# A change to a kernel

A Trainium2 kernel in Tile for eight cores. Each change is traced through the code before it is run; then its result is given, and at the end why.

## The inputs

From the reference program:

~~~python
D_MODEL = 2048
BATCH = 1
SEQ = 256
DEPTH = 2
CHUNK = 64
N_MIXERS = 2
HEAD_DIM = 64
N_HEADS = D_MODEL // HEAD_DIM
D_DECAY_LORA = max(32, int(round(1.8 * D_MODEL ** 0.5 / 32)) * 32)
D_AAA_LORA = max(32, int(round(1.8 * D_MODEL ** 0.5 / 32)) * 32)
D_GATE_LORA = max(32, int(round(0.6 * D_MODEL ** 0.8 / 32)) * 32)
D_FF = -(-8 * D_MODEL // (3 * 256)) * 256
Q_BLOCK = 128
RMS_EPS = 1e-6
GN_EPS = 64e-5
kernel_name = "rwkv7_fox_interleaved_hybrid"
_drawn_inputs = setup_float32
def setup_float32(seed: int = 0) -> dict:
    key = jax.random.key(0)
    ks = iter(jax.random.split(key, 40))
    D, H, N = D_MODEL, N_HEADS, HEAD_DIM
    nA = (DEPTH + N_MIXERS - 1) // N_MIXERS
    nB = DEPTH // N_MIXERS
    f32 = jnp.float32
    def nrm(shape, fan_in, scale=1.0):
        return scale * fan_in ** -0.5 * jax.random.normal(next(ks), shape, f32)
    def gain(shape):
        return 1.0 + 0.02 * jax.random.normal(next(ks), shape, f32)
    def unif(shape, lo, hi):
        return jax.random.uniform(next(ks), shape, f32, lo, hi)
    def small(shape, scale):
        return scale * jax.random.normal(next(ks), shape, f32)
    return {
        "x": jax.random.normal(next(ks), (BATCH, SEQ, D), f32),
        "a_norm_g": gain((nA, D)),
        "a_mix": unif((nA, 6, D), 0.0, 1.0),
        "a_w_rkv": nrm((nA, 3, D, D), D),
        "a_w0": unif((nA, D), -6.5, -1.5),
        "a_w1": nrm((nA, D, D_DECAY_LORA), D),
        "a_w2": nrm((nA, D_DECAY_LORA, D), D_DECAY_LORA, 0.5),
        "a_a0": small((nA, D), 0.1),
        "a_a1": nrm((nA, D, D_AAA_LORA), D),
        "a_a2": nrm((nA, D_AAA_LORA, D), D_AAA_LORA, 0.5),
        "a_g1": nrm((nA, D, D_GATE_LORA), D),
        "a_g2": nrm((nA, D_GATE_LORA, D), D_GATE_LORA),
        "a_k_k": 0.85 + small((nA, D), 0.05),
        "a_k_a": 1.0 + small((nA, D), 0.05),
        "a_r_k": small((nA, H, N), 0.1),
        "a_lnx_g": gain((nA, D)),
        "a_lnx_b": small((nA, D), 0.02),
        "a_w_o": nrm((nA, D, D), D),
        "b_norm_g": gain((nB, D)),
        "b_w_in": nrm((nB, D, 4 * D + 3 * H), D),
        "b_b_f": unif((nB, H), 1.0, 5.0),
        "b_qn_g": gain((nB, N)),
        "b_kn_g": gain((nB, N)),
        "b_on_g": gain((nB, D)),
        "b_w_o": nrm((nB, D, D), D),
        "f_norm_g": gain((DEPTH, D)),
        "f_w_gu": nrm((DEPTH, D, 2 * D_FF), D),
        "f_w_d": nrm((DEPTH, D_FF, D), D_FF),
        "final_g": gain((D,)),
    }
def setup_float32(seed=0):
    import zlib
    import numpy as np
    out = dict(_drawn_inputs(seed))
    spreads = {}
    factors = {'a_w1': 4.608,
     'a_w2': 4.52,
     'a_lnx_g': 4.463,
     'a_lnx_b': 2.922,
     'b_norm_g': 4.427,
     'b_qn_g': 8.0,
     'b_kn_g': 8.0,
     'b_on_g': 6.878,
     'f_norm_g': 2.859,
     'final_g': 2.737}
    for name, (base, spread) in spreads.items():
        noise = np.random.default_rng([zlib.crc32(name.encode()), seed]).standard_normal(out[name].shape)
        drawn = base * np.exp(spread * noise) if base else spread * noise
        out[name] = __import__('jax').numpy.asarray(drawn.astype(out[name].dtype))
    for name, factor in factors.items():
        out[name] = (out[name] * factor).astype(out[name].dtype)
    return out
def setup_inputs():
    return {k: jnp.asarray(v).astype(jnp.bfloat16) for k, v in setup_float32(0).items()}
~~~

## The kernel

This version passes the check below. Parts that the changes do not touch are left out, as marked.

~~~python
import math
import numpy as np
import ml_dtypes
import concourse.bass as bass
from concourse import mybir
F32 = mybir.dt.float32
F32R = mybir.dt.float32r
F16 = mybir.dt.float16
BF16 = mybir.dt.bfloat16
A = mybir.AluOpType
AF = mybir.ActivationFunctionType
AX = mybir.AxisListType
KAPPA = 0.5 * math.exp(-0.5)
EIGHT = ("core_a", "core_b", "hbm")
def input_shard_spec():
    e = EIGHT
    col = (None, e)
    return {
# ... lines 19 to 28 left out
        "a_w_o": (None, e, None),
# ... lines 30 to 70 left out
(I_TRI, I_SH, I_E, I_BO, I_ST, I_IN, I_P16T, I_O16, I_O32, I_P16, I_NEG, I_ONE) = range(12)
def kernel(tc, ins, outs):
    nc = tc.nc
    V, S, P, T = nc.vector, nc.scalar, nc.gpsimd, nc.tensor
    out = outs[0]
    x = ins["x"]
    f = lambda ap: ap.bitcast(F32)
    GROUPS = [list(range(8))]
    early_np, packed, cols_np, sel_np = _tables()
    c_early = nc.inline_tensor(early_np, name="c_early")
    c_packed = nc.inline_tensor(packed, name="c_packed")
    c_cols = nc.inline_tensor(cols_np, name="c_cols")
    c_sel = nc.inline_tensor(sel_np, name="c_sel")
    import contextlib
    es = contextlib.ExitStack()
    cst = es.enter_context(tc.sbuf_pool(name="cst", bufs=1))
    wring = es.enter_context(tc.sbuf_pool(name="wring", bufs=12))
# ... lines 88 to 101 stand in the diff
    gB = xin.tile([128, 2048], BF16, name="gB")
    cea = cst.tile([128, 3, 128], BF16, name="cea")
    mix96 = xin.tile([96, 128], BF16, name="mix96")
    lw = xin.tile([128, 16, 56], BF16, name="lw")
    w2a = cst.tile([97, 512], BF16, name="w2a")
    prm = cst.tile([128, 5, 256], BF16, name="prm")
    ccol = cst.tile([128, 8], F32, name="ccol")
    D(out=xt[0][:, 0:1024], in_=x[0, 0:128, 0:1024])
    S.dma_start(out=xt[0][:, 1024:2048], in_=x[0, 0:128, 1024:2048])
    for q in range(2):
        S.dma_start(out=gB[:, 1024 * q:1024 * q + 1024], in_=ins["a_norm_g"][0, 1024 * q:1024 * q + 1024].partition_broadcast(128))
    D(out=cea[:].rearrange("p a b -> p (a b)"), in_=c_early[:, :])
    D(out=mix96[:], in_=ins["a_mix"][0].rearrange("a (k c) -> (a k) c", c=128))
    D(out=xt[1][:], in_=x[0, 128:256, :])
    for nm, c0, n in (("a_w1", 0, 12), ("a_a1", 12, 12), ("a_g1", 24, 32)):
        D(out=lw[:, :, c0:c0 + n], in_=ins[nm][0].rearrange("(k p) c -> p k c", p=128))
    P.dma_start(out=ccol[:], in_=c_cols[:, :])
    P.dma_start(out=w2a[0:96, 0:256], in_=ins["a_w2"][0])
    P.dma_start(out=w2a[0:96, 256:512], in_=ins["a_a2"][0])
    P.dma_start(out=w2a[96:97, 0:256], in_=ins["a_w0"][0:1, :])
    P.dma_start(out=w2a[96:97, 256:512], in_=ins["a_a0"][0:1, :])
    for i, ap in enumerate([ins["a_k_k"][0, :], ins["a_k_a"][0, :]]):
        P.dma_start(out=prm[:, i, :], in_=ap.partition_broadcast(128))
# ... lines 125 to 127 left out
    gate = [None]
    def after(d, ins_):
        tc.add_manual_dep(d.ins, ins_.ins.name, mybir.DependencyInfo(mybir.DependencyClass.Sync, mybir.DependencyReason.DATA),
                          reason="let an exchange go first")
    def wload(parts, W=3):
        t_ = ring[0].tile([128, 2048], BF16, name="w")
        for dst, src in parts(t_):
            d = nc.sync.dma_start(out=dst, in_=src)
            if len(w_dmas) >= W:
                tc.add_manual_dep(d.ins, w_dmas[-W].ins.name,
                                  mybir.DependencyInfo(mybir.DependencyClass.Sync, mybir.DependencyReason.DATA),
                                  reason="bound the weight loads in flight")
            if gate[0] is not None:
                after(d, gate[0])
                gate[0] = None
            w_dmas.append(d)
        return t_
    def wload_cols(src2d, kh, c0, n, W=3):
        view = src2d.rearrange("(k p) c -> p k c", p=128)[:, 8 * kh:8 * kh + 8, c0 if isinstance(c0, slice) else bass.ds(c0, n)]
        t_ = wload(lambda t_: [(t_[:, 0:8 * n].rearrange("p (k c) -> p k c", k=8), view)], W=W)
        return t_[:, 0:8 * n].rearrange("p (k c) -> p k c", k=8)
# ... lines 149 to 157 left out
    cf = cst.tile([128, 4, 128], F32, name="cf")
    idh = cst.tile([128, 128], F16, name="idh")
    indr = cst.tile([128, 4], F32R, name="indr")
    selh = cst.tile([8, 512], F16, name="selh")
    kah = cst.tile([128, 256], F32, name="kah")
# ... lines 163 to 169 left out
    for hf in range(2):
        V.memset(lorT[hf][96:97, 0:2, :], 1.0)
    def consts1():
        V.tensor_copy(idh[:], cea[:, 0, :])
# ... lines 174 to 177 left out
    def consts2():
        mv = mixT[:].rearrange("p (a k) -> p a k", a=6)
        for a0, c0, n in ((3, 0, 12), (4, 12, 12), (5, 24, 32)):
            P.tensor_tensor(lws[:, :, c0:c0 + n], lw[:, :, c0:c0 + n], mv[:, a0, :].unsqueeze(2).broadcast_to([128, 16, n]), A.mult)
    def consts3():
        P.tensor_copy(cr[:, 0:2, :], cea[:, 1:3, :])
        P.tensor_copy(cf[:, 2, :], cea[:, 0, :])
    def consts4():
        P.tensor_copy(cr[:, 2:4, :], cpk[:, I_SH:I_E + 1, :])
        P.tensor_copy(cf[:, 0, :], cpk[:, I_TRI, :])
        P.tensor_copy(cf[:, 1, :], cpk[:, I_BO, :])
        P.tensor_copy(cf[:, 3, :], cpk[:, I_ONE, :])
        P.tensor_copy(indr[:], ccol[:, 4:8])
        P.tensor_scalar(kah[:], prm[:, 1, :], 0.5, 0.0, A.mult, A.add)
    def params2():
        D(out=cpk[:].rearrange("p a b -> p (a b)"), in_=c_packed[:, :])
        D(out=g2[:], in_=ins["a_g2"][0].rearrange("(k p) c -> p k c", p=128))
    def params2b():
        for i, ap in enumerate([ins["a_r_k"][0].rearrange("h n -> (h n)"), ins["a_lnx_g"][0, :], ins["a_lnx_b"][0, :]]):
            D(out=prm[:, 2 + i, :], in_=ap.partition_broadcast(128))
        for hf in range(2):
            D(out=xres[hf][:], in_=x[0, bass.ds(pid * 16 + 128 * hf, 16), :].rearrange("t (g c) -> (t g) c", g=8))
        for i, ap in enumerate([ins["f_norm_g"][0, :], ins["b_norm_g"][0, :], ins["f_norm_g"][1, :], ins["final_g"][:]]):
            src = ap.rearrange("(g c) -> g c", g=8)
            D(out=gw[:, i, :], in_=bass.AP(tensor=src.tensor, offset=src.offset, ap=[[0, 16], [256, 8], [1, 256]]))
    def params3():
        D(out=selb[:], in_=c_sel[:, :])
        D(out=fxp[:, 0, :], in_=ins["b_qn_g"][0, :].partition_broadcast(128))
        D(out=fxp[:, 1, :], in_=ins["b_kn_g"][0, :].partition_broadcast(128))
        D(out=onb[:], in_=ins["b_on_g"][0, :].partition_broadcast(128))
        D(out=bfb[:], in_=ins["b_b_f"][0, :].partition_broadcast(128))
# ... lines 209 to 213 left out
    def bc(ap, n):
        return ap.unsqueeze(2).broadcast_to([ap.shape[0], ap.shape[1], n])
    def h4(ap, n=64):
        return ap.rearrange("p (h n) -> p h n", n=n)
    def rsqrt(dst, src, n):
        P.tensor_tensor(dst, src, mhalf[:, 0:n], A.pow)
# ... lines 220 to 230 left out
    def norm_sq(hf):
        junk = xin.tile([128, 2048], F16, name="junk")
        ss2 = xin.tile([128, 2], F32, name=f"ssx{hf}")
        for q in range(2):
            sl = slice(1024 * q, 1024 * q + 1024)
            S.activation(junk[:, sl], xt[hf][:, sl], AF.Square, accum_out=ss2[:, q:q + 1])
        stat[hf]["ss2"] = ss2
    def norm_g(hf):
        xg = xin.tile([128, 2048], F16, name=f"xg{hf}")
        for q in range(2):
            sl = slice(1024 * q, 1024 * q + 1024)
            V.tensor_tensor(xg[:, sl], xt[hf][:, sl], gB[:, sl], A.mult)
        stat[hf]["xg"] = xg
    def norm_rs(hf):
        ss2 = stat[hf]["ss2"]
        ss = wk.tile([128, 1], F32, name="ss")
        V.tensor_tensor(ss[:], ss2[:, 0:1], ss2[:, 1:2], A.add)
# ... lines 248 to 256 stand in the diff
        for q in range(4):
            p = pacc([128, 4, 128])
            for k in range(4):
                T.matmul(p[:, k, :], xg[:, 512 * q + 128 * k:512 * q + 128 * k + 128], dg[:], start=True, stop=True)
            (V.tensor_copy if q % 2 and hf == 0 else S.copy)(hT[:, 4 * q:4 * q + 4, t0:t0 + 128], p[:])
    def shift(hf):
        t0 = 128 * hf
        for q in range(2):
            sl = slice(8 * q, 8 * q + 8)
            V.tensor_tensor(xx[:, sl, t0:t0 + 128], hT[:, sl, t0 + 1:t0 + 129], hT[:, sl, t0 + 2:t0 + 130], A.subtract)
    xm = [None] * 3
    def mix_tiles():
        for j in (1, 2, 0):
            xm[j] = [wring.tile([128, 2048], F16, name="w")[:].rearrange("p (k t) -> p k t", k=8) for _ in range(2)]
    def xmv(j, hf, k):
        return xm[j][k // 8][:, k % 8, 128 * hf:128 * hf + 128]
    def mix_add(j, hf):
        t0 = 128 * hf
# ... lines 275 to 282 stand in the diff
            S.activation(xm[2][k // 8][:, k % 8, :], xx[:, k, :], AF.Copy, scale=mixT[:, 32 + k:33 + k])
    def mix_r(k0, k1):
        for k in range(k0, k1):
            P.tensor_scalar(xm[0][k // 8][:, k % 8, :], xx[:, k, :], mixT[:, k:k + 1], 0.0, A.mult, A.add)
    lp = [None, None]
    lsg = [None, None]
    def lora_h(hf):
        lp[hf] = psm(hf, [128, 512])
        for k in range(16):
            T.matmul(lp[hf][:, 0:56], hview(hf, k), lw[:, k, :], start=(k == 0), stop=False)
    def lora_x(hf):
        for k in range(16):
            T.matmul(lp[hf][:, 0:56], xx[:, k, 128 * hf:128 * hf + 128], lws[:, k, :], start=False, stop=(k == 15))
    def lora_send(hf):
        cc = cc_holder["cc"]
        p = lp[hf]
        ls = wk.tile([128, 56], F16, name="ls")
        th = wk.tile([128, 32], F32, name="lth")
        S.activation(ls[:, 0:12], p[:, 0:12], AF.Tanh)
        S.activation(th[:], p[:, 24:56], AF.Tanh, scale=0.5)
        V.tensor_copy(ls[:, 12:24], p[:, 12:24])
        lsg[hf] = V.tensor_scalar(ls[:, 24:56], th[:], 0.5, 0.5, A.mult, A.add)
        s_ = nsem()
        cc.remote_dma_broadcast_einops(lab[hf][:], ls[:], remote_sem=s_, repeat="R p f -> S p R f")
        cc.wait_inc(s_, 16, acquire=[lab[hf][:]])
    st = [dict(), dict()]
    acc3 = [None] * 3
    def proj(j, hf, wr, split=False):
        if acc3[j] is None:
            acc3[j] = pacc([128, 512])
        dst = acc3[j][:, 256 * hf:256 * hf + 256]
        st[hf]["rkv"[j]] = dst
        if split:
            for k in range(16):
                T.matmul(dst, hview(hf, k), wr[j][k // 8][:, k % 8, :], start=(k == 0), stop=False)
                if k % 4 == 3:
                    yield
        for k in range(16):
            T.matmul(dst, xmv(j, hf, k), wr[j][k // 8][:, k % 8, :], start=(k == 0 and not split), stop=(k == 15))
            if k % 4 == 3:
                yield
    def mask(i, n):
        return cpk[:, i:i + 1, :].broadcast_to([128, n, 128])
    def lora2(hf, sc):
        d = st[hf]
        p = psm(hf, [128, 4, 256], F16)
        lc = wk.tile([128, 2, 8, 12], F16, name="lc")
        lg = wk.tile([128, 8, 32], F16, name="lgc")
        V.tensor_copy(lc[:], lab[hf][:, :, 0:24].rearrange("p r (j c) -> p j r c", j=2))
        P.tensor_copy(lg[:], lab[hf][:, :, 24:56])
        for q in range(2):
            T.transpose(p[0:96, q, 0:128], lc[:, q, :, :], idh[:])
        lt = lorT[hf]
        V.tensor_copy(lt[0:96, 0:2, :], p[0:96, 0:2, 0:128])
        yield
# ... lines 338 to 344 stand in the diff
        for q in range(2):
            T.transpose(p[:, 2 + q, 0:128], lg[:, 4 * q:4 * q + 4, :], idh[:])
        c = psm(hf, [128, 512])
# ... lines 348 to 356 stand in the diff
        d["e"] = e1, e2, e3
# ... lines 358 to 409 stand in the diff
        X, Xt, X2, X2t = mt("X"), mt("Xt"), mt("X2"), mt("X2t")
        At, Ta, Tb, Tm, W = mt("At"), mt("Ta"), mt("Tb"), mt("Tm"), mt("W")
        Ak, Rb, Rk = mt("Ak"), mt("Rb"), mt("Rk")
        d["At"], d["Ak"], d["Rb"], d["Rk"] = At, Ak, Rb, Rk
        G = [slice(0, 2), slice(2, 4)]
        def evac(dst, src, e):
            (V.tensor_copy if e else S.copy)(dst, src)
        def outer(l, lc_, r_, rc):
            ps = [psm(hf, [128, 2, 128]) for _ in range(2)]
            for q in range(2):
                for e in range(2):
                    o = 64 * e
                    T.matmul(ps[e][:, q, :], l[o:o + 64, q, lc_, :], r_[o:o + 64, q, rc, :], start=True, stop=True)
            return ps
        d["outer"], d["G"] = outer, G
        def grp(p_, e, lhs, rhs, extra=None):
            for i in (2 * e, 2 * e + 1):
                T.matmul(p_[:, i, :], lhs[:, i, :], rhs[:, i, :], start=True, stop=extra is None)
                if extra is not None:
                    T.matmul(p_[:, i, :], idh[:], extra[:, i, :], start=False, stop=True)
        id2 = idh[:].unsqueeze(1).broadcast_to([128, 2, 128])
# ... lines 431 to 516 stand in the diff
        if hf == 0:
            v32 = sct([128, 256], F32R, "v32")
# ... lines 519 to 549 stand in the diff
            yield
        pr = psm(hf, [128, 256])
        for h in range(4):
            sl = slice(64 * h, 64 * h + 64)
            if hf == 1:
                o = 64 * (h % 2)
                T.matmul(pr[:, sl], ar[:, h // 2, 0, :], S0bd[:, h // 2, o:o + 64], start=True, stop=False)
            T.matmul(pr[:, sl], d["Ak"][:, hx(h), :], v16[:, sl], start=(hf == 0), stop=True)
        R = sct([128, 256], F16, "R")
        S.copy(R[:], pr[:])
        yield
        pz = psm(hf, [128, 256])
        for h in range(4):
            sl = slice(64 * h, 64 * h + 64)
            T.matmul(pz[:, sl], T5[:, hx(h), :], R[:, sl], start=True, stop=True)
        U = sct([128, 256], F16, "U")
        S.copy(U[:], pz[:])
        yield
        pw = psm(hf, [128, 256])
        for h in range(4):
            sl = slice(64 * h, 64 * h + 64)
            T.matmul(pw[64:128, sl], At[0:64, hx(h), 64:128], U[0:64, sl], start=True, stop=True)
        Wz = sct([128, 256], F16, "Wz")
        S.copy(Wz[64:128, :], pw[64:128, :])
        yield
        pu = psm(hf, [128, 256])
        for h in range(4):
            sl = slice(64 * h, 64 * h + 64)
            T.matmul(pu[64:128, sl], T5[64:128, hx(h), 64:128], Wz[64:128, sl], start=True, stop=True)
        V.tensor_tensor(U[64:128, :], pu[64:128, :], U[64:128, :], A.add)
        yield
        py_ = psm(hf, [128, 256])
        for h in range(4):
            sl = slice(64 * h, 64 * h + 64)
            if hf == 1:
                o = 64 * (h % 2)
                T.matmul(py_[:, sl], ar[:, h // 2, 1, :], S0bd[:, h // 2, o:o + 64], start=True, stop=False)
# ... lines 587 to 593 stand in the diff
            pst = psm(hf, [128, 2, 128])
            for q in range(2):
# ... lines 596 to 602 stand in the diff
        lt = lorT[hf]
# ... lines 604 to 622 stand in the diff
        y_hold.append(yh)
        yield
    def state_in():
        pf = psm(1, [128, 2, 2])
        for q in range(2):
            sl = slice(128 * q, 128 * q + 128)
            T.matmul(pf[:, q, :], st[0]["th"][:, sl], indr[:, 0:2], start=True, stop=False)
            T.matmul(pf[:, q, :], st[1]["th"][:, sl], indr[:, 2:4], start=False, stop=True)
        fac = wk.tile([128, 2, 2], F32, name="fac")
        S.activation(fac[:], pf[:], AF.Exp, bias=ccol[:, 3:4], scale=-KAPPA)
        for q in range(2):
            for h2 in range(2):
                o = 64 * h2
                V.tensor_scalar(S0bd[o:o + 64, q, o:o + 64], st[0]["sraw"][o:o + 64, q, o:o + 64], fac[o:o + 64, q, 0:1], None, A.mult)
    def out_proj(hf, yh, wo):
        p = psm(hf, [128, 8, 128], F16)
        for q in range(2):
            T.transpose(p[:, q, :], yh[:, 128 * q:128 * q + 128], idh[:])
        yT = wk.tile([128, 2, 128], F16, name="yT")
        V.tensor_copy(yT[:], p[:, 0:2, :])
        for n in range(4):
            a = psm(hf, [128, 512])
            for q in range(2):
                T.matmul(a[:], yT[:, q, :], wo[q][:, 512 * n:512 * n + 512], start=(q == 0), stop=(q == 1))
            if n % 2:
                V.tensor_copy(par[hf][:, 512 * n:512 * n + 512], a[:])
            else:
                S.copy(par[hf][:, 512 * n:512 * n + 512], a[:])
# ... lines 651 to 659 left out
    def combine(hf, gi, on_pe):
        r = rsb[hf]
        xn = wk.tile([128, 256], F32, name=f"xn{hf}")
        if on_pe:
            ps1 = psm(hf, [128, 512])
            for R in range(8):
                T.matmul(ps1[:, 0:256], idh[:], r[:, R, :], start=(R == 0), stop=(R == 7))
            V.tensor_tensor(xn[:], ps1[:, 0:256], xres[hf][:], A.add)
        else:
            s1 = wk.tile([128, 4, 256], F32, name="s1", bufs=1)
            V.tensor_tensor(s1[:], r[:, 0:4, :], r[:, 4:8, :], A.add)
            V.tensor_tensor(s1[:, 0:2, :], s1[:, 0:2, :], s1[:, 2:4, :], A.add)
            V.tensor_tensor(s1[:, 0, :], s1[:, 0, :], s1[:, 1, :], A.add)
            V.tensor_tensor(xn[:], s1[:, 0, :], xres[hf][:], A.add)
        xres[hf] = xn
        sq = wk.tile([128, 256], F16, name="sqc")
        ss = wk.tile([128, 1], F32, name="ss")
        S.activation(sq[:], xn[:], AF.Square, accum_out=ss[:])
        xg = wk.tile([128, 256], F32, name="xgc")
        P.tensor_tensor(xg[:], xn[:], gw[:, gi, :], A.mult)
        yield
        p = psm(hf, [128, 512])
        T.matmul(p[:, 0:1], cf[:, 1, :], ss[:], start=True, stop=True)
        s2 = wk.tile([128, 1], F32, name="ss2")
        V.tensor_scalar(s2[:], p[:, 0:1], 1.0 / 2048, 1e-6, A.mult, A.add)
        rs = wk.tile([128, 1], F32, name="rs")
        rsqrt(rs[:], s2[:], 1)
        yield xg, rs
    def xchg(hf, gi, on_pe=False):
# ... lines 689 to 692 left out
        xg, rs = v_
        hh = wk.tile([128, 256], F16, name="hh")
        V.tensor_scalar(hh[:], xg[:], rs[:], None, A.mult)
# ... lines 696 to 709 left out
    def ffn(hf, wg, wu, acts):
        for b in range(3):
# ... lines 712 to 722 left out
            t_ = wk.tile([128, 2, 128], F32, name="tht")
# ... lines 724 to 740 left out
    def fox_proj(hf, wi, wsm, fx):
# ... lines 742 to 744 left out
        src = agb[hf][0][:].rearrange("p r (q g t) -> p q g r t", q=2, g=8)
# ... lines 746 to 789 left out
    def fox_post(hf, fx):
# ... lines 791 to 796 left out
        sq = fx.tile([128, 512], F32, name="sqf")
# ... lines 798 to 820 left out
        pt = psm(hf, [128, 8, 128], F16)
# ... lines 822 to 827 left out
    def fox_attn(hf, fx, hold):
# ... lines 829 to 846 left out
        for h2 in range(2):
            p = ps_[h2]
            nm = wk.tile([128, 2], F32, name="nm")
            V.tensor_reduce(nm[:], p[:].rearrange("p a b c -> p a (b c)"), AX.X, A.max, negate=True)
            for q in range(2):
                h = 2 * q + h2
                S.activation(pr[:, h, 0:nb, :], p[:, q, :, :], AF.Exp, bias=nm[:, q:q + 1], accum_out=rsum[:, h:h + 1])
        yield
        pt = psm(hf, [128, 4, 2, 128], F16)
        for h in range(4):
            for kb in range(nb):
                T.transpose(pt[:, h, kb, :], pr[:, h, kb, :], idh[:])
        V.tensor_copy(pTs[:, :, 0:nb, :], pt[:, :, 0:nb, :])
        yield
        po = psm(hf, [128, 256])
        for h in range(4):
            sl = slice(64 * h, 64 * h + 64)
            for kb in range(nb):
                T.matmul(po[:, sl], pTs[:, h, kb, :], st[kb]["vh"][:, sl], start=(kb == 0), stop=(kb == nb - 1))
# ... lines 866 to 868 left out
        V.tensor_tensor(h4(o[:]), h4(po[:]), bc(rl[:], 64), A.mult)
        sq = fx.tile([128, 256], F32, name="sqo")
        S.activation(sq[:], o[:], AF.Square)
        s4 = wk.tile([128, 4], F32, name="ss4")
        V.tensor_reduce(s4[:], h4(sq[:]), AX.X, A.add)
        V.tensor_scalar(s4[:], s4[:], 1.0 / 64, 1e-6, A.mult, A.add)
        r4 = wk.tile([128, 4], F32, name="rs4")
        rsqrt(r4[:], s4[:], 4)
        V.tensor_tensor(h4(o[:]), h4(o[:]), bc(r4[:], 64), A.mult)
# ... lines 878 to 881 left out
    def final(hf, on_pe=False):
# ... lines 883 to 886 left out
        xg, rs = v_
        ob = wk.tile([128, 256], BF16, name="ob")
        V.tensor_scalar(ob[:], xg[:], rs[:], None, A.mult)
# ... lines 890 to 895 left out
    def weave(main, side, pts):
        n = 0
        for _ in main:
            n += 1
            for _ in range(pts.count(n)):
                next(side, None)
        for _ in side:
            pass
    def drain(g):
        for _ in g:
            pass
    def load_gu(l):
        g_, u_ = [], []
        for c0, n in ((0, 256), (256, 256), (512, 192)):
            for lst, base in ((g_, 0), (u_, 5632)):
                lst.append([wload_cols(ins["f_w_gu"][l], kh, pid * 704 + (base + c0), n) for kh in range(2)])
        return g_, u_
    def load_wd(l):
        r = []
        for i in range(6):
            m = 128 if i < 5 else 64
            r.append(wload(lambda t_: [(t_[0:m, :], ins["f_w_d"][l, 128 * i:128 * i + m, :])]))
        return r
    shared = [b[0][:] for b in agb] + [b[:] for b in rsb] + [b[:] for b in lab]
# ... lines 920 to 984 stand in the diff
        def outs1():
# ... lines 986 to 1013 stand in the diff
        es_x.close()
        wring2 = es.enter_context(tc.sbuf_pool(name="wring2", bufs=13, reuse_waits="tile"))
        fx = es.enter_context(tc.sbuf_pool(name="fx", bufs=1, reuse_waits="tile"))
        gqk = fx.tile([128, 8, 64], F32, name="gqk")
        onh = fx.tile([128, 256], F32, name="onh")
        negh = fx.tile([128, 2, 512], F16, name="negh")
        P.memset(negh[:], 0.0)
        P.tensor_copy(selh[:], selb[:])
        for h in range(4):
            P.tensor_copy(negh[:, 0, 128 * h:128 * h + 128], cpk[:, I_NEG, :])
        for h in range(2):
            P.tensor_copy(negh[:, 1, 256 * h + 128:256 * h + 256], cpk[:, I_NEG, :])
        for h in range(4):
            P.tensor_scalar(gqk[:, h, :], fxp[:, 0, :], 0.125, 0.0, A.mult, A.add)
            P.tensor_copy(gqk[:, 4 + h, :], fxp[:, 1, :])
        P.tensor_scalar(onh[:], onb[:], 0.5, 0.0, A.mult, A.add)
# ... lines 1030 to 1032 left out
        for j in range(3):
            D(out=wsm[:, :, j, :], in_=ins["b_w_in"][0, :, :].rearrange("(k p) c -> p k c", p=128)[:, :, bass.ds(pid * 4 + (8192 + 32 * j), 4)])
        wi = [None] * 4
        for j in (1, 2, 0, 3):
            wi[j] = [wload_cols(ins["b_w_in"][0], kh, pid * 256 + 2048 * j, 256) for kh in range(2)]
# ... lines 1038 to 1045 left out
        wo2 = [wload(lambda t_, q=q: [(t_[:], ins["b_w_o"][0, 128 * q:128 * q + 128, :])]) for q in range(2)]
        oA, oB = [], []
        weave(fox_proj(1, wi, wsm, fx), chain(fox_post(0, fx), fox_attn(0, fx, oA)), [1, 3, 4, 6, 7, 8])
        wd = load_wd(1)
        drain(out_proj(0, oA[0], wo2))
        xa = xchg(0, 2, True)
        fb = chain(fox_post(1, fx), fox_attn(1, fx, oB))
        for _ in range(3):
            next(fb)
        next(xa)
        next(fb)
        drain(fb)
        drain(out_proj(1, oB[0], wo2))
        drain(xa)
# ... lines 1060 to 1065 left out
        drain(final(1, True))
        es_m.close()
    es.close()
~~~

## The check

Each version is built for the chip and then run in the instruction-level simulator with its race detector on. The run must end, and the outputs must be finite and agree with the reference within bounds. A version can fail by a data race, a semaphore race, a deadlock, NaN or inf, wrong values, a read of memory that it has not written, or a refusal by the build. The simulator fills memory that was never written with NaN and refuses most reads of bytes that still belong to an earlier tile. Tile gives a tile its slot at its first write; tiles of one tag take their slots in the order in which the code first writes them, while other ready work may be reordered; a deadlock over slots is found when the kernel is built.

## Change 1, to the kernel above

~~~diff
--- before.py
+++ after.py
@@ -88,14 +88,15 @@
     ex = es.enter_context(tc.sbuf_pool(name="ex", bufs=1))
     wk = es.enter_context(tc.sbuf_pool(name="wk", bufs=2))
     psA = es.enter_context(tc.psum_pool(name="psA", bufs=4))
-    psS = [es.enter_context(tc.psum_pool(name=f"psS{i}", bufs=2)) for i in range(2)]
+    psS = es.enter_context(tc.psum_pool(name="psS", bufs=4))
     def pacc(shape, dt=F32):
         return psA.tile(shape, dt, name="acc")
     def psm(hf, shape, dt=F32):
-        return psS[hf].tile(shape, dt, name=f"sm{hf}")
+        return psS.tile(shape, dt, name="sm")
     es_x = contextlib.ExitStack()
     mixp = es_x.enter_context(tc.sbuf_pool(name="mixp", bufs=1))
     es_in = contextlib.ExitStack()
+    sc1 = es_x.enter_context(tc.sbuf_pool(name="sc1", bufs=1))
     xin = es_in.enter_context(tc.sbuf_pool(name="xin", bufs=1))
     D = nc.sync.dma_start
     xt = [xin.tile([128, 2048], BF16, name=f"xt{hf}") for hf in range(2)]
@@ -248,9 +249,11 @@
         V.tensor_scalar(ss[:], ss[:], 1.0 / 2048, 1e-6, A.mult, A.add)
         rs = wk.tile([128, 1], F32, name="rs")
         rsqrt(rs[:], ss[:], 1)
+        yield
         dg = xin.tile([128, 128], F16, name=f"dg{hf}")
         V.tensor_scalar(dg[:], idh[:], rs[:], None, A.mult)
         stat[hf]["dg"] = dg
+        yield
     def norm_T(hf):
         xg, dg = stat[hf]["xg"], stat[hf]["dg"]
         t0 = 2 + 128 * hf
@@ -275,8 +278,8 @@
         for q in range(2):
             v_ = xm[j][q][:, :, t0:t0 + 128]
             V.tensor_tensor(v_, v_, hT[:, 8 * q:8 * q + 8, t0 + 2:t0 + 130], A.add)
-    def mix_k(hf):
-        for k in range(16):
+    def mix_k(hf, k0=0, k1=16):
+        for k in range(k0, k1):
             V.tensor_scalar(xmv(1, hf, k), xx[:, k, 128 * hf:128 * hf + 128], mixT[:, 16 + k:17 + k], None, A.mult)
     def mix_v(k0, k1):
         for k in range(k0, k1):
@@ -338,7 +341,7 @@
         z = psm(hf, [128, 512])
         T.matmul(z[:, 0:256], lt[0:97, 0, :], w2a[:, 0:256], start=True, stop=True)
         T.matmul(z[:, 256:512], lt[0:97, 1, :], w2a[:, 256:512], start=True, stop=True)
-        th = sc.tile([128, 512], F32R, name=f"th{hf}")
+        th = sc1.tile([128, 512], F32R, name=f"th{hf}")
         S.activation(th[:], z[:], AF.Tanh, scale=0.5)
         d["th"] = th
         yield
@@ -348,9 +351,9 @@
         T.matmul(c[:, 0:256], cr[:, 0, :], th[:, 0:256], start=True, stop=True)
         T.matmul(c[:, 256:512], cr[:, 1, :], th[:, 0:256], start=True, stop=True)
         S.copy(lt[:, 2:4, :], p[:, 2:4, 0:128])
-        e1 = sc.tile([128, 256], F32, name="e1")
-        e2 = sc.tile([128, 256], F32, name="e2")
-        e3 = sc.tile([128, 256], F32, name=f"e3{hf}")
+        e1 = sc1.tile([128, 256], F32, name=f"e1{hf}")
+        e2 = sc1.tile([128, 256], F32, name=f"e2{hf}")
+        e3 = sc1.tile([128, 256], F32, name=f"e3{hf}")
         S.activation(e2[:], c[:, 0:256], AF.Exp, bias=ccol[:, 1:2], scale=KAPPA)
         S.activation(e1[:], c[:, 256:512], AF.Exp, bias=ccol[:, 2:3], scale=-KAPPA)
         S.activation(e3[:], c[:, 0:256], AF.Exp, bias=ccol[:, 0:1], scale=-KAPPA)
@@ -358,52 +361,51 @@
         yield
     def scan_inv(hf, sc):
         d = st[hf]
-        sp = sc
+        sp = sc1
         def sct(shape, dt, nm):
-            return sc.tile(shape, dt, name=f"{nm}{hf}")
-        e1, e2, e3 = d["e"]
+            return sc[0].tile(shape, dt, name=f"{nm}{hf}")
         kp = d["k"]
-        tha = f(d["th"][:, 256:512])
         kk = sp.tile([128, 256], F32, name="kk")
         V.tensor_tensor(kk[:], kp, prm[:, 0, :], A.mult)
         sq = sp.tile([128, 256], F32, name="sq")
         S.activation(sq[:], kk[:], AF.Square)
-        m = sp.tile([128, 256], F32, name="m")
-        V.scalar_tensor_tensor(m[:], tha, -1.0, kah[:], A.add, A.mult)
+        yield
         ss = wk.tile([128, 4], F32, name="ss4")
         V.tensor_reduce(ss[:], h4(sq[:]), AX.X, A.add)
         V.tensor_scalar(ss[:], ss[:], 1e-24, None, A.max)
         rs = wk.tile([128, 4], F32, name="rs4")
         rsqrt(rs[:], ss[:], 4)
+        yield
+        e1, e2, e3 = d["e"]
+        tha = f(d["th"][:, 256:512])
+        m = sp.tile([128, 256], F32, name="m")
+        V.scalar_tensor_tensor(m[:], tha, -1.0, kah[:], A.add, A.mult)
+        V.tensor_tensor(h4(kk[:]), h4(kk[:]), bc(rs[:], 64), A.mult)
         k2 = sct([128, 256], F32, "k2")
         V.scalar_tensor_tensor(k2[:], m[:], 1.0, kp, A.add, A.mult)
-        kt = sct([128, 256], F32R, "kt")
-        V.tensor_tensor(kt[:], k2[:], e2[:], A.mult)
-        V.tensor_tensor(h4(kk[:]), h4(kk[:]), bc(rs[:], 64), A.mult)
+        yield
         at = sp.tile([128, 256], F32, name="at")
         V.scalar_tensor_tensor(at[:], kk[:], -1.0, e1[:], A.mult, A.mult)
         V.scalar_tensor_tensor(kk[:], tha, 1.0, kk[:], A.add, A.mult)
+        yield
         bt = sct([128, 256], F32R, "bt")
         V.scalar_tensor_tensor(bt[:], kk[:], 0.5, e2[:], A.mult, A.mult)
+        kt = sct([128, 256], F32R, "kt")
+        V.tensor_tensor(kt[:], k2[:], e2[:], A.mult)
         d["k2"], d["kt"], d["bt"] = k2, kt, bt
         yield
-        p1 = psm(hf, [128, 2, 2, 128])
+        p1 = psm(hf, [128, 2, 128])
         p2 = psm(hf, [128, 2, 128])
-        for q in range(2):
-            sl = slice(128 * q, 128 * q + 128)
-            T.transpose(p1[:, q, 1, :], f(kt[:, sl]), cf[:, 2, :])
-        for q in range(2):
-            sl = slice(128 * q, 128 * q + 128)
-            T.transpose(p2[:, q, :], at[:, sl], cf[:, 2, :])
-        for q in range(2):
-            sl = slice(128 * q, 128 * q + 128)
-            T.transpose(p1[:, q, 0, :], f(bt[:, sl]), cf[:, 2, :])
+        p3 = psm(hf, [128, 2, 128])
+        for p_, src in ((p1, at[:]), (p2, f(bt[:])), (p3, f(kt[:]))):
+            for q in range(2):
+                T.transpose(p_[:, q, :], src[:, 128 * q:128 * q + 128], cf[:, 2, :])
         ar = sct([128, 2, 2, 128], F32R, "ar")
         bk = sct([128, 2, 2, 128], F32R, "bk")
         d["ar"], d["bk"] = ar, bk
-        S.copy(ar[:, :, 0, :], p2[:])
-        S.copy(bk[:, 0], p1[:, 0])
-        V.tensor_copy(bk[:, 1], p1[:, 1])
+        S.copy(ar[:, :, 0, :], p1[:])
+        V.tensor_copy(bk[:, :, 0, :], p2[:])
+        S.copy(bk[:, :, 1, :], p3[:])
         yield
         def mt(nm):
             return sct([128, 4, 128], F16, nm)
@@ -431,86 +433,87 @@
         def both(p_, lhs, rhs, extra=None):
             grp(p_, 0, lhs, rhs, extra)
             grp(p_, 1, lhs, rhs, extra)
-        def out2(dst, p_):
-            S.copy(dst[:, 0:2, :], p_[:, 0:2, :])
-            V.tensor_copy(dst[:, 2:4, :], p_[:, 2:4, :])
+        def cpS(dst, p_):
+            S.copy(dst[:], p_[:])
+        def cpV(dst, p_):
+            V.tensor_copy(dst[:], p_[:])
         def new():
             return psm(hf, [128, 4, 128])
         ps = outer(ar, 0, bk, 0)
+        ps2 = outer(bk, 0, ar, 0)
         for e in range(2):
             V.tensor_tensor(X[:, G[e], :], ps[e][:], mask(I_P16, 2), A.mult)
-        ps = outer(bk, 0, ar, 0)
         for e in range(2):
-            V.tensor_tensor(Xt[:, G[e], :], ps[e][:], mask(I_P16T, 2), A.mult)
-        for e in range(2):
-            V.tensor_tensor(At[:, G[e], :], ps[e][:], mask(I_ST, 2), A.mult)
+            V.tensor_tensor(Xt[:, G[e], :], ps2[e][:], mask(I_P16T, 2), A.mult)
         for e in range(2):
             P.tensor_tensor(Ta[:, G[e], :], Xt[:, G[e], :], id2, A.add)
         yield
         pq, pqt = new(), new()
         both(pq, Xt, X)
         both(pqt, X, Xt)
-        out2(X2, pq)
-        out2(X2t, pqt)
+        for e in range(2):
+            V.tensor_tensor(At[:, G[e], :], ps2[e][:], mask(I_ST, 2), A.mult)
+        cpS(X2, pq)
+        cpV(X2t, pqt)
         yield
         pq, pqt = new(), new()
         both(pq, X2t, X2)
         both(pqt, X2, X2t)
-        out2(X, pq)
-        out2(Xt, pqt)
+        cpS(X, pq)
+        cpV(Xt, pqt)
         yield
         p8, pt = new(), new()
         E8 = X2t
         both(pt, X2, Ta, Ta)
-        out2(Tb, pt)
+        cpS(Tb, pt)
         both(p8, Xt, X)
-        for e in range(2):
-            V.tensor_tensor(E8[:, G[e], :], p8[:, G[e], :], id2, A.add)
+        V.tensor_tensor(E8[:], p8[:], idh[:].unsqueeze(1).broadcast_to([128, 4, 128]), A.add)
         yield
         pt = new()
         both(pt, X, Tb, Tb)
-        out2(Ta, pt)
+        cpS(Ta, pt)
         yield
         pt, pm_ = new(), new()
         both(pm_, Ta, E8)
-        out2(Tm, pm_)
         both(pt, E8, Ta)
-        out2(Tb, pt)
+        cpS(Tm, pm_)
+        cpV(Tb, pt)
         yield
         pw_ = new()
         both(pw_, At, Tm)
-        for e in range(2):
-            V.tensor_tensor(W[:, G[e], :], pw_[:, G[e], :], mask(I_O16, 2), A.mult)
+        V.tensor_tensor(W[:], pw_[:], mask(I_O16, 4), A.mult)
         yield
         pm_, pt = new(), new()
         both(pm_, Tb, W, Tm)
-        out2(X, pm_)
         both(pt, W, Tb, Tb)
-        out2(Ta, pt)
+        cpS(X, pm_)
+        cpS(Ta, pt)
         yield
         pw_ = new()
         both(pw_, At, X)
-        for e in range(2):
-            V.tensor_tensor(W[:, G[e], :], pw_[:, G[e], :], mask(I_O32, 2), A.mult)
+        V.tensor_tensor(W[:], pw_[:], mask(I_O32, 4), A.mult)
         yield
         pt = new()
         both(pt, W, Ta, Ta)
-        out2(Tb, pt)
+        cpS(Tb, pt)
         d["T5"] = Tb
         yield
     def hx(h):
         return 2 * (h % 2) + h // 2
     def scan_rv(hf, sc):
         d = st[hf]
-        sp = sc
+        sp = sc1
         def sct(shape, dt, nm):
-            return sc.tile(shape, dt, name=f"{nm}{hf}")
+            return sc[0].tile(shape, dt, name=f"{nm}{hf}")
         ar, bk, outer, G = d["ar"], d["bk"], d["outer"], d["G"]
-        rp = d["r"]
         e3 = d["e"][2]
-        ps = outer(bk, 1, ar, 0)
-        for e in range(2):
-            V.tensor_tensor(d["Ak"][:, G[e], :], ps[e][:], mask(I_ST, 2), A.mult)
+        def masked(dst, ps, m_):
+            raw = wk.tile([128, 4, 128], F32, name="raw", bufs=1)
+            for e in range(2):
+                S.copy(raw[:, G[e], :], ps[e][:])
+            P.tensor_tensor(dst[:], raw[:], mask(m_, 4), A.mult)
+        masked(d["Ak"], outer(bk, 1, ar, 0), I_ST)
+        yield
         v16 = sct([128, 256], F16, "v16")
         S.copy(v16[:], d["v"])
         d["v16"] = v16
@@ -519,31 +522,32 @@
             P.tensor_copy(v32[:], v16[:])
             d["v32"] = v32
         yield
-        rkw = sp.tile([128, 256], F32, name="sq")
+        rkw = sct([128, 256], F32, "rkw")
         P.tensor_tensor(rkw[:], d["k2"][:], prm[:, 2, :], A.mult)
-        rt = sp.tile([128, 256], F32, name="m")
+        rt = sct([128, 256], F32, "rt")
+        rp = d["r"]
         V.tensor_tensor(rt[:], rp, e3[:], A.mult)
-        V.tensor_tensor(rkw[:], rp, rkw[:], A.mult)
-        bon = wk.tile([128, 4], F32, name=f"bon{hf}")
-        V.tensor_reduce(bon[:], h4(rkw[:]), AX.X, A.add)
         p1 = psm(hf, [128, 2, 128])
         for q in range(2):
             T.transpose(p1[:, q, :], rt[:, 128 * q:128 * q + 128], cf[:, 2, :])
         S.copy(ar[:, :, 1, :], p1[:])
+        yield
+        V.tensor_tensor(rkw[:], rp, rkw[:], A.mult)
+        bon = wk.tile([128, 4], F32, name=f"bon{hf}")
+        V.tensor_reduce(bon[:], h4(rkw[:]), AX.X, A.add)
         bv = sct([128, 256], F32, "bv")
         P.tensor_tensor(h4(bv[:]), h4(v16[:]), bc(bon[:], 64), A.mult)
         P.tensor_tensor(bv[:], bv[:], prm[:, 4, :], A.add)
         d["bv"] = bv
         yield
-        for dst, c in (("Rb", 0), ("Rk", 1)):
-            ps = outer(bk, c, ar, 1)
-            for e in range(2):
-                V.tensor_tensor(d[dst][:, G[e], :], ps[e][:], mask(I_IN, 2), A.mult)
+        masked(d["Rb"], outer(bk, 0, ar, 1), I_IN)
+        yield
+        masked(d["Rk"], outer(bk, 1, ar, 1), I_IN)
         yield
     def scan_out(hf, sc, y_hold):
         d = st[hf]
         def sct(shape, dt, nm):
-            return sc.tile(shape, dt, name=f"{nm}{hf}")
+            return sc[0].tile(shape, dt, name=f"{nm}{hf}")
         ar, v16, T5, At = d["ar"], d["v16"], d["T5"], d["At"]
         if hf == 1:
             state_in()
@@ -587,7 +591,16 @@
             T.matmul(py_[:, sl], d["Rk"][:, hx(h), :], v16[:, sl], start=(hf == 0), stop=False)
             T.matmul(py_[:, sl], d["Rb"][:, hx(h), :], U[:, sl], start=False, stop=True)
         yt = sct([128, 256], F32, "k2")
-        S.copy(yt[:], py_[:])
+        bst = wk.tile([128, 4, 6], F32, name="bst")
+        mvr = wk.tile([128, 4, 2], F32, name="mvr")
+        for h in range(4):
+            V.bn_stats(bst[:, h, :], py_[:, 64 * h:64 * h + 64])
+        for h in range(4):
+            V.bn_aggr(mvr[:, h, :], bst[:, h, :])
+        vs = wk.tile([128, 4], F32, name="vs")
+        V.tensor_scalar(vs[:], mvr[:, :, 1:2].rearrange("p a b -> p (a b)"), 64e-5, None, A.add)
+        rs2 = wk.tile([128, 4], F32, name="rs4")
+        rsqrt(rs2[:], vs[:], 4)
         if hf == 0:
             U32 = sct([128, 256], F32R, "U32")
             P.tensor_copy(U32[:], U[:])
@@ -596,7 +609,7 @@
                 sl = slice(128 * q, 128 * q + 128)
                 T.matmul(pst[:, q, :], d["kt"][:, sl], d["v32"][:, sl], start=True, stop=False)
                 T.matmul(pst[:, q, :], d["bt"][:, sl], U32[:, sl], start=False, stop=True)
-            sraw = sc.tile([128, 2, 128], F32, name="sraw")
+            sraw = sc[0].tile([128, 2, 128], F32, name="sraw")
             S.copy(sraw[:], pst[:])
             d["sraw"] = sraw
         yield
@@ -604,19 +617,12 @@
         pg = psm(hf, [128, 256])
         T.matmul(pg[:], lt[:, 2, :], g2[:, 0, :], start=True, stop=False)
         T.matmul(pg[:], lt[:, 3, :], g2[:, 1, :], start=False, stop=True)
-        bst = wk.tile([128, 4, 6], F32, name="bst")
-        mvr = wk.tile([128, 4, 2], F32, name="mvr")
-        for h in range(4):
-            V.bn_stats(bst[:, h, :], yt[:, 64 * h:64 * h + 64])
-        for h in range(4):
-            V.bn_aggr(mvr[:, h, :], bst[:, h, :])
-        vs = wk.tile([128, 4], F32, name="vs")
-        V.tensor_scalar(vs[:], mvr[:, :, 1:2].rearrange("p a b -> p (a b)"), 64e-5, None, A.add)
-        rs2 = wk.tile([128, 4], F32, name="rs4")
-        rsqrt(rs2[:], vs[:], 4)
-        V.tensor_tensor(h4(yt[:]), h4(yt[:]), bc(mvr[:, :, 0:1].rearrange("p a b -> p (a b)"), 64), A.subtract)
+        nm = wk.tile([128, 4], F32, name="nmr")
+        V.scalar_tensor_tensor(nm[:], mvr[:, :, 0:1].rearrange("p a b -> p (a b)"), -1.0, rs2[:], A.mult, A.mult)
+        for h in range(4):
+            sl = slice(64 * h, 64 * h + 64)
+            S.activation(yt[:, sl], py_[:, sl], AF.Identity, bias=nm[:, h:h + 1], scale=rs2[:, h:h + 1])
         V.tensor_tensor(yt[:], yt[:], prm[:, 3, :], A.mult)
-        V.tensor_tensor(h4(yt[:]), h4(yt[:]), bc(rs2[:], 64), A.mult)
         V.tensor_tensor(yt[:], yt[:], d["bv"][:], A.add)
         yh = wk.tile([128, 256], F16, name=f"yh{hf}")
         V.tensor_tensor(yh[:], yt[:], pg[:], A.mult)
@@ -920,65 +926,58 @@
     with tc.collective(replica_groups=GROUPS, shared_outs=shared, sems=NS) as cc:
         cc_holder["cc"] = cc
         ET = mybir.EngineType
+        sc = [None]
         ALL = {ET.PE, ET.Activation, ET.DVE, ET.Pool}
         wr = [None] * 3
         wr[1] = [wload_cols(ins["a_w_rkv"][0, 1], kh, 0, 256, W=6) for kh in range(2)]
         wr[2] = [wload_cols(ins["a_w_rkv"][0, 2], kh, 0, 256, W=6) for kh in range(2)]
         mix_tiles()
         es_m = contextlib.ExitStack()
-        es_m.enter_context(tc.manual_schedule(engines=ALL))
+        es_m.enter_context(tc.manual_schedule(engines=ALL | {ET.SP}))
         V.memset(hT[:, :, 1:2], 0.0)
         consts1()
         consts3()
+        rs0, rs1 = norm_rs(0), norm_rs(1)
         norm_sq(0)
         norm_g(0)
-        norm_rs(0)
+        drain(rs0)
         norm_T(0)
         consts1b()
         norm_sq(1)
         norm_g(1)
+        next(rs1)
         shift(0)
+        lora_h(0)
+        drain(rs1)
         consts2()
-        lora_h(0)
-        norm_rs(1)
         mix_k(0)
         norm_T(1)
         lora_x(0)
-        lora_h(1)
         lora_send(0)
         gate[0] = lsg[0]
+        params2()
         wr[0] = [wload_cols(ins["a_w_rkv"][0, 0], kh, 0, 256, W=6) for kh in range(2)]
-        params2()
         params2b()
         shift(1)
         mix_v(0, 8)
+        P.tensor_scalar(kah[:], prm[:, 1, :], 0.5, 0.0, A.mult, A.add)
         mix_r(0, 8)
-        drain(proj(1, 0, wr, split=True))
-        lora_x(1)
-        mix_k(1)
-        lora_send(1)
-        gate[0] = lsg[1]
-        wo = [wload(lambda t_, q=q: [(t_[:], ins["a_w_o"][0, 128 * q:128 * q + 128, :])]) for q in range(2)]
-        params3()
-        es_in.close()
-        sc = es_x.enter_context(tc.sbuf_pool(name="sc", bufs=1, reuse_waits="tile"))
+        mix_k(1, 0, 8)
         yA, yB = [], []
         def chain(*gs):
             for g in gs:
                 for _ in g:
                     yield
         def mixq():
-            mix_v(8, 16)
+            mix_v(8, 12)
+            yield
+            mix_v(12, 16)
             yield
             mix_r(8, 16)
             yield
-            for hf in range(2):
-                for j in (2, 0):
-                    mix_add(j, hf)
-                    yield
-        def late(gf, *a):
-            for _ in gf(*a):
-                yield
+        def addq(hf):
+            mix_add(0, hf)
+            yield
         def outs0():
             yield from scan_out(0, sc, yA)
             yield from out_proj(0, yA[0], wo)
@@ -986,28 +985,56 @@
             yield from scan_out(1, sc, yB)
             yield from out_proj(1, yB[0], wo)
         streams = {
-            "A": chain(lora2(0, sc), scan_inv(0, sc)),
-            "G": chain(proj(1, 1, wr, split=True), proj(2, 0, wr), proj(0, 0, wr), proj(2, 1, wr), proj(0, 1, wr)),
+            "K": proj(1, 0, wr, split=True),
+            "l": lora2(0, sc),
+            "A": scan_inv(0, sc),
+            "G": chain(proj(1, 1, wr, split=True), proj(2, 0, wr, split=True), addq(0), proj(0, 0, wr), proj(2, 1, wr, split=True), addq(1), proj(0, 1, wr)),
             "m": mixq(),
             "r": scan_rv(0, sc),
             "o": outs0(),
-            "B": chain(lora2(1, sc), scan_inv(1, sc)),
+            "k": lora2(1, sc),
+            "B": scan_inv(1, sc),
             "q": scan_rv(1, sc),
             "p": outs1(),
             "x": xchg(0, 0, True),
+        }
+        done = {c_: 0 for c_ in streams}
+        need = {
+            ("A", 2): [("l", 3)], ("B", 0): [("G", 8)], ("B", 2): [("k", 3)],
+            ("G", 12): [("m", 2)], ("G", 16): [("m", 3)],
+            ("r", 0): [("A", 7)], ("r", 1): [("G", 16)], ("r", 2): [("G", 21)],
+            ("q", 0): [("B", 7)], ("q", 1): [("G", 29)], ("q", 2): [("G", 34)],
+            ("o", 0): [("A", 17), ("r", 2)], ("o", 4): [("r", 6)],
+            ("p", 0): [("o", 5), ("B", 17)], ("p", 1): [("q", 2)], ("p", 5): [("q", 6)],
+            ("x", 0): [("o", 12)],
         }
         def play(seq):
             for c_ in seq.replace(" ", ""):
                 if c_ == "c":
                     consts4()
                 else:
+                    for (o_, n_) in need.get((c_, done[c_]), ()):
+                        while done[o_] < n_:
+                            play(o_)
+                    done[c_] += 1
                     next(streams[c_], None)
-        play("A GG A GG A c A mm GG A G G A m")
-        play("A GG m A GG A GG r A GG r A r B A mm B A G G B A GG B A GG")
-        play("o GG B o B o B o B o B o q B q o B o q B o B o B o B")
-        play("p p x p x p x p x p x p p")
+        play("KKKK KK l KK")
+        mix_k(1, 8, 16)
+        play("l")
+        lora_h(1)
+        lora_x(1)
+        play("A")
+        lora_send(1)
+        gate[0] = lsg[1]
+        wo = [wload(lambda t_, q=q: [(t_[:], ins["a_w_o"][0, 128 * q:128 * q + 128, :])]) for q in range(2)]
+        params3()
+        es_in.close()
+        sc[0] = es_x.enter_context(tc.sbuf_pool(name="sc", bufs=1, reuse_waits="tile"))
+        play("A G l m GG A m m GG A A GG c A")
         wg, wu = load_gu(0)
-        for c_ in "ArGmoBqpx":
+        play("G A k G G A k G r A k G G A G G r A G B A G r B G A B G r A G B r A G B r A G B A B G")
+        play("o G B G o G B G o G B q o G B q G o B q B o q B o q B o q B o B o B o B")
+        for c_ in "KlAGmrokBqpx":
             drain(streams[c_])
         acts = []
         weave(ffn(0, wg, wu, acts), xchg(1, 0), [3, 5, 7, 9])
~~~

### Trace

1. Hunks in order.
 - Pools: `psS` becomes one pool, `bufs=4`, tag "sm" for both halves. `sc1` is a new SBUF pool under `xin`.
 - `norm_rs` gains two yields; `mix_k` takes a range.
 - `lora2`: `th`, `e1`, `e2`, `e3` move to `sc1`, per half.
 - `scan_inv`: new segments; `p1`, `p2`, `p3` replace a packed bank; `At` is read one segment later; evacuations are whole-tile.
 - `scan_rv`: `masked` goes through `raw`; `rkw` and `rt` get own tags.
 - `scan_out`: statistics read `py_` in PSUM, and `py_` lives across a yield.
 - Driver: SP joins `manual_schedule`; new streams, `need` table, order; v uses `split=True` without `mix_add`.

2. PSUM space: 4 acc + 4 sm = 8 banks, as 4 + 2·2 before. A `[128,4,128]` F32 tile is 2048 bytes, one bank.

3. `scan_inv(0, sc)` starts before `sc[0]` exists: does it dereference None? The first segment uses `kk` and `sq` from `sc1`; the second uses `wk`. The first `sct` is `k2`, third segment. `play("A")` runs one segment before `sc[0] = ...`; the rest follow. `lora2` names only `sc1`. This closes.

4. Untagged halves in `sc1`: `kk`, `sq`, `m`, `at` have one slot for A and B. A's last uses: `kk` in segment 5, `at` in 6. Before the first B, A has run 1 segment, then 5, then more. B's writes wait on releases already earlier in every queue, so no cycle arises.

5. The `need` counts. `split` gives 8 yields, otherwise 4. G: proj(1,1) ends at 8, proj(2,0) at 16, addq at 17, proj(0,0) at 21, proj(2,1) at 29, addq at 30, proj(0,1) at 34. `("r", 1): [("G", 16)]` covers `d["v"]`; `("r", 2): 21` covers `d["r"]`; q has 29 and 34. Segment 13 of G reads `xm[2]`, needing m 2: `mix_v` is done to 16. addq(0) needs m 3: `mix_r` is done. `scan_inv` has 16 yields, `T5` in segment 16, so 17 is safe. scan_rv has 6; `("o", 4): [("r", 6)]` covers Rb and Rk. `sraw` is set in o's fifth segment, `("p", 0): [("o", 5), ...]`. p's first segment reads `d["v16"]` although q 2 is only demanded at p 1; p is first played in the closing drain order `KlAGmrokBqpx`, after q. This closes.

6. v without `mix_add`: the first pass adds h·W, the second (xx·mix)·W, in one group. `start` is set only at the first k of the first pass. The k half-0 group has finished before half 1's `start` clears the bank's bits. Bits are cleared, not data, as the Trainium skill's PSUM page says, so half 0's sum survives.

7. The wring slots: 12. First writes in order: wr1 (2), wr2 (2), xm1 (2), wr0 (2), xm2[0], xm0[0], wo (2), making 12. xm2[1] is thirteenth and waits for a release, the first being wr1[0], last read in G segment 6. ScalarE stands at m1 until then. PE's program up to G 6: G1, l3, G2 to G6; l3's ScalarE work precedes m1, and A3 to A5 run on VectorE. No PE item before G 6 needs ScalarE after m1.
 xm0[1] is fourteenth, written by GpSimd in m3, released by wr1[1] after G 8. Before G 8 on PE stands A6: does A6 need GpSimd work behind m3? It reads `cf[:, 2, :]`, written by `consts3` early; `consts4` ("c"), behind m3, writes slices 0, 1, 3 only. `at`, `bt`, `kt` come from VectorE, and the GpSimd `rsqrt` is in A2, before m. A3 reads `kah`, which the added early `P.tensor_scalar(kah...)` supplies. No cycle, given dependences by bytes.

8. SP in program order: wo takes slots 11 and 12 without waiting. The 12 `load_gu(0)` tiles need every slot, the last two after `out_proj(1)`. p is drained before x, so PE reaches that projection without x. The remote sends of the exchanges are on omitted lines; even on SP, out_proj(1) does not wait for half 0's exchange.

9. The sm slots. Tiles held over a yield: `p` of lora2, `lp[0]`, `lp[1]`, `ps2`, `py_`. Around lora_h(1): `p`, `lp[1]`, one transient. In A8 with k's `p`: `ps2` two, `p`, `pq` make four, and `pqt` waits. Does its wait close a cycle? `V.tensor_tensor(At...)` reads `ps2` without needing `pqt`, so two slots free. B7 needs all four, but it is played before `py_` is taken; with `py_` held, B12 needs two of three remaining, q3 and B13 one each. `p` of k needs k3, but three other slots still rotate through A8, k2, r1 and A9; slots come from a free pool, so no strict ring forces `p` out.

10. `bk` layout: before, `p1[:, q, 1]` was kt and index 0 bt; now `bk[:, :, 0, :]` from `p2` (bt) and `[:, :, 1, :]` from `p3` (kt). Identical. `ar` gets at from `p1`.

11. Inverse chain: E8 overwrites X2t after its last read in the prior segment; Tb, X, Ta are rewritten after their matmuls in queue order. Products are the same; only evacuation engines differ.

12. Group norm: `nm` = −mean·rs2, and `AF.Identity` computes y·rs2 + nm, equal to (y − mean)·rs2. ScalarE reads PSUM with `[128,1]` bias and scale pointers, legal; `bn_stats` has one PSUM input. `yt` shares tag k2, whose old readers are in A and r, before o 5.
 `masked`: ScalarE evacuates PSUM, GpSimd reads only SBUF `raw`, legal.

13. xin users after `es_in.close()`: lora_h(1) and lora_x(1), with `lw` and `lws`, come before it; `norm_T(1)` too. `mix_v(8, 12)` reads `xx`, which the earlier code also read after the close.

14. Space: `sc1` is th 4 KiB, e 6, four scratch 4 = 14 KiB, against about 12 leaving `sc`; plus rkw and rt 4 and `raw` 2: some 8 KiB growth. The total cannot be formed from the printed lines.

15. Weighing: the riskiest new access is xm0[1]'s late slot with GpSimd held until G 8; the early `kah` write and the disjoint `cf` slice close it. Remaining doubt: the SBUF total and slot waits in omitted lines. The forecast is a pass.

Verdict before the run: it passes the check (chance of passing: 70 in 100).

### Result

The version passed the check.

## Why change 1 passed

A near version deadlocked:

~~~text
concourse.bass_interp.DeadlockException: Deadlock detected!
Tile w_506 (needed by I-507, InstDMACopy from kernel.py::136) is waiting for a slot of tag 'w' (without tag= or offset=, a tile's tag is its name) of pool 'wring' (bufs=12); all of that tag's slots are held by w_191, w_193, w_197, w_199, w_350, w_352, w_489, w_491, w_498, w_500, w_502, w_504.
If the tiles on a line above must be live at the same time, raise bufs= for their tag or give some of them another tag.
Core 0, ins I-509, InstDMACopy from kernel.py::136 deadlocked waiting for instruction I-507, InstDMACopy from kernel.py::136 to start in instruction I-509
[cut]
~~~

From that version to this one:

~~~diff
--- before.py
+++ after.py
@@ -1029,8 +1029,8 @@
         wo = [wload(lambda t_, q=q: [(t_[:], ins["a_w_o"][0, 128 * q:128 * q + 128, :])]) for q in range(2)]
         params3()
-        wg, wu = load_gu(0)
         es_in.close()
         sc[0] = es_x.enter_context(tc.sbuf_pool(name="sc", bufs=1, reuse_waits="tile"))
         play("A G l m GG A m m GG A A GG c A")
+        wg, wu = load_gu(0)
         play("G A k G G A k G r A k G G A G G r A G B A G r B G A B G r A G B r A G B r A G B A B G")
         play("o G B G o G B G o G B q o G B q G o B q B o q B o q B o q B o B o B o B")
~~~

The change most easily breaks on the 12 slots of tag `w`. The rule is the one stated under "The check": tiles of one tag take slots at first write, in code order. Before any `mixq` tile, twelve are written: `wr[1]`, `wr[2]`, `xm[1]`, `wr[0]`, `xm[2][0]`, `xm[0][0]` and `wo`, all pairs but the two single tiles. The second halves `xm[2][1]` and `xm[0][1]` come only in `mixq`. `wg, wu = load_gu(0)` stands after `play("A G l m GG A m m GG A A GG c A")`, so those halves are thirteenth and fourteenth and take slots that `proj(1, 1)` frees in G 6, before it finishes at G 8. Every later release is then reachable.

The near version called `load_gu(0)` before that play. Likely reading of the message by id spacing: five `params3` loads explain the gap from w_491 to w_498, so `w_498` to `w_504` are the first four FFN tiles and `w_506` the fifth. The four took the slots of `wr[1]` and `xm[1]`. Still held were `wr[2]`, `xm[2][0]`, `xm[0][0]`, `wr[0]` and `wo`. Freeing `wr[2]` needs `proj(2, ...)`, which reads `xm[2][1]`, whose first write stood behind the FFN tiles. The message, as far as it is shown, names only the waiting loads and the holders.

On a chip. No chip run of this version is shown, and a pass in the simulator leaves that open.

The trace in hindsight. Step 7 decided it: its slot order, with twelve tiles and then the two late `xm` halves, is right, but it never says that `load_gu(0)` must come after them; step 8 counts those 12 tiles without that order. Step 7 has one false point: "released by wr1[1] after G 8". `xm[1][0]` also has its last read in G 6 (second pass, k below 8), so G 6 frees two slots, enough for both late halves. Step 15 repeats it: "GpSimd held until G 8". The pass settles the SBUF total left open in step 14 and the PSUM slot rotation of step 9. Step 13's claim about `xx` rested on a pool in left-out lines. Step 1 misstates one hunk: `At` is written, not read, one segment later.

To carry over. When weight loads are moved in a kernel whose work tiles share the loads' tag, list the tag's first writes in code order and check that every tile needed to free a slot is first written before the loads that wait for it.
